# A change to a kernel

A Trainium2 kernel in Tile. Each change is traced through the code before it is run; then its result is given, and at the end why.

## The inputs

From the reference program:

~~~python
D_MODEL = 1024
BATCH = 1
SEQ = 256
DEPTH = 2
HEAD_DIM = 64
N_Q_HEADS = 16
N_KV_HEADS = 4
GROUP = N_Q_HEADS // N_KV_HEADS
WINDOW = 128
BLOCK = 128
ROT_DIM = HEAD_DIM // 4
ROPE_THETA = 500000.0
Q_WIDTH = N_Q_HEADS * HEAD_DIM
KV_WIDTH = N_KV_HEADS * HEAD_DIM
D_RNN = 1024
RNN_BLOCKS = 16
RNN_BW = D_RNN // RNN_BLOCKS
CONV_WIDTH = 4
LRU_C = 8.0
POOL_WINDOWS = (2, 4, 8, 16)
N_POOL_GROUPS = len(POOL_WINDOWS)
D_POOL = 1024
POOL_GW = D_POOL // N_POOL_GROUPS
N_BRANCHES = 3
D_FF = 4 * D_MODEL
EPS = 1e-6
NEG_INF = -1e30
D_IN = Q_WIDTH + 2 * KV_WIDTH + 2 * D_RNN + D_POOL + N_BRANCHES * D_MODEL
SPLITS = tuple(np.cumsum([Q_WIDTH, KV_WIDTH, KV_WIDTH, D_RNN, D_RNN, D_POOL]).tolist())
kernel_name = "hybrid_swa_rglru_pool_gated_block"
_drawn_inputs = setup_inputs
def setup_inputs(seed: int = 0) -> dict:
    key = jax.random.key(seed)
    ks = jax.random.split(key, 24)
    f32 = jnp.float32
    def nrm(k, shape, fan_in):
        return jax.random.normal(k, shape, f32) * (fan_in ** -0.5)
    def gain(k, shape):
        return 1.0 + 0.05 * jax.random.normal(k, shape, f32)
    L = DEPTH
    a0 = jax.random.uniform(ks[11], (L, D_RNN), f32, 0.9, 0.999)
    return {
        "x": jax.random.normal(ks[0], (BATCH, SEQ, D_MODEL), f32),
        "norm_mix_pre": gain(ks[1], (L, D_MODEL)),
        "norm_mix_post": gain(ks[2], (L, D_MODEL)),
        "w_in": nrm(ks[3], (L, D_MODEL, D_IN), D_MODEL),
        "attn_sinks": 0.5 * jax.random.normal(ks[4], (L, N_Q_HEADS), f32),
        "w_attn_br": nrm(ks[5], (L, Q_WIDTH, D_MODEL), Q_WIDTH),
        "conv_w": nrm(ks[6], (L, CONV_WIDTH, D_RNN), CONV_WIDTH),
        "conv_b": 0.01 * jax.random.normal(ks[7], (L, D_RNN), f32),
        "w_rg_a": nrm(ks[8], (L, RNN_BLOCKS, RNN_BW, RNN_BW), RNN_BW),
        "b_rg_a": 0.01 * jax.random.normal(ks[9], (L, D_RNN), f32),
        "w_rg_i": nrm(ks[10], (L, RNN_BLOCKS, RNN_BW, RNN_BW), RNN_BW),
        "b_rg_i": 0.01 * jax.random.normal(ks[12], (L, D_RNN), f32),
        "lru_lambda": jnp.log(a0) - jnp.log1p(-a0),
        "w_rnn_br": nrm(ks[13], (L, D_RNN, D_MODEL), D_RNN),
        "w_pool_groups": nrm(ks[14], (L, N_POOL_GROUPS, POOL_GW, POOL_GW), POOL_GW),
        "pool_scale": gain(ks[15], (L, D_POOL)),
        "w_pool_br": nrm(ks[16], (L, D_POOL, D_MODEL), D_POOL),
        "w_out": nrm(ks[17], (L, D_MODEL, D_MODEL), D_MODEL),
        "norm_mlp_pre": gain(ks[18], (L, D_MODEL)),
        "norm_mlp_post": gain(ks[19], (L, D_MODEL)),
        "w_mlp_up": nrm(ks[20], (L, D_MODEL, D_FF), D_MODEL),
        "w_mlp_down": nrm(ks[21], (L, D_FF, D_MODEL), D_FF),
    }
def setup_inputs(seed=0):
    import zlib
    import numpy as np
    out = dict(_drawn_inputs(seed))
    spreads = {}
    factors = {'attn_sinks': 4.217, 'conv_b': 4.258, 'b_rg_a': 62.322, 'b_rg_i': 39.283}
    for name, (base, spread) in spreads.items():
        noise = np.random.default_rng([zlib.crc32(name.encode()), seed]).standard_normal(out[name].shape)
        drawn = base * np.exp(spread * noise) if base else spread * noise
        out[name] = __import__('jax').numpy.asarray(drawn.astype(out[name].dtype))
    for name, factor in factors.items():
        out[name] = (out[name] * factor).astype(out[name].dtype)
    return out
~~~

## The kernel

This version passes the check below. Parts that the changes do not touch are left out, as marked.

~~~python
from contextlib import ExitStack
import numpy as np
import concourse.bacc as bacc
import concourse.bass as bass
import concourse.tile as tile
from concourse import mybir
from concourse.bass_utils import run_bass_kernel_spmd
F32 = mybir.dt.float32
F32R = mybir.dt.float32r
BF16 = mybir.dt.bfloat16
AF = mybir.ActivationFunctionType
ALU = mybir.AluOpType
PSUM = bass.MemoryType.PSUM
L = 2
D = 1024
T = 256
P = 128
NC_ = 8
EPS = 1e-6
WINDOWS = (2, 4, 8, 16)
HU_COLS = 1024
HP = 200
WARM = (6, 3)
X_AFTER = {0: ((1, 0),), 1: ((0, 1), (1, 1))}
NRAW = 7
NTMP = 28
NHI = 8
MID = 1
CST = 6
ATT = (1, 5, 4, 6)
AHEAD = 2
RGD = 4
FINE = (8, 8)
PLAIN = 6
LAST = 3
UPS = (2, 1, 1, 2, 1, 1, 2, 1, 1, 1)
NBLK = 16
SQRT_2_PI = 0.7978845608028654
ORDER = (
    "pp0 gp0 pp1 pp2 gp1 pp3 yr0 yr1 pg0 pg1 yr2 yr3 bp0 bp1 "
    "xr0 ga0 xr1 xr2 ga1 xr3 ba0 ba1 gr0 gr1 br0 br1"
).split()
KV_ORDER = ((0, 0), (0, 1), (1, 0), (1, 1), (2, 0), (2, 1), (3, 0), (3, 1))
OUT_ORDER = (0, 1, 4, 5, 2, 3, 6, 7)
PG_PRE, PG_MLP, PCONVW, PCONVB, PBA, PBI, PLAM, PSCALE, PSINK = 0, 8, 16, 48, 56, 64, 72, 80, 88
NPAR = 104
def trunk(ctx, tc, x, wts, rgw, par, gpost, eye, ctab, out):
    nc = tc.nc
    V, A, PE, G = nc.vector, nc.scalar, nc.tensor, nc.gpsimd
    const = ctx.enter_context(tc.tile_pool(name="const", bufs=1))
    raws = ctx.enter_context(tc.tile_pool(name="raws", bufs=NRAW))
    his = ctx.enter_context(tc.tile_pool(name="his", bufs=NHI))
    los = ctx.enter_context(tc.tile_pool(name="los", bufs=8))
    acts = ctx.enter_context(tc.tile_pool(name="acts", bufs=2))
    tmp = ctx.enter_context(tc.tile_pool(name="tmp", bufs=NTMP))
    gpool = ctx.enter_context(tc.tile_pool(name="gpool", bufs=1))
    small = ctx.enter_context(tc.tile_pool(name="small", bufs=24))
    psum = ctx.enter_context(tc.tile_pool(name="psum", bufs=8, space=PSUM))
    def hp(fn):
        def run(*a):
            with tc.high_priority(HP):
                return fn(*a)
        return run
    def ttile(shape, dt=F32, nm="t"):
        return tmp.tile(shape, dt, tag="t", name=nm)
    def stile(n, nm="s"):
        return small.tile([P, 16], F32, tag="s", name=nm)[:, 0:n]
    def bank(shape, nm="ps"):
        return psum.tile(shape, F32, tag="b", name=nm)
    def split(hi, lo, src, scale=None):
        if scale is None:
            A.activation(hi, src, AF.Copy)
            V.tensor_tensor(out=lo, in0=src, in1=hi.bitcast(F32), op=ALU.subtract)
        else:
            A.activation(hi, src, AF.Copy, scale=scale)
            V.scalar_tensor_tensor(out=lo, in0=src, scalar=scale, in1=hi.bitcast(F32),
                                   op0=ALU.mult, op1=ALU.subtract)
    def mm3(o, lh, ll, rh, rl, start, stop, **kw):
        PE.matmul(o, lh, rh, start=start, stop=False, **kw)
        PE.matmul(o, lh, rl, start=False, stop=False, **kw)
        PE.matmul(o, ll, rh, start=False, stop=stop, **kw)
    h = const.tile([P, 2, D], F32, name="h")
    idt = const.tile([P, P], F32, name="idt")
    cst = const.tile([P, ctab.shape[1]], F32, name="cst")
    prm = const.tile([P, L, NPAR], F32, name="prm")
    nc.sync.dma_start(h[:, 0, 0:512], x[0:P, 0:512])
    nc.scalar.dma_start(idt[:], eye)
    nc.scalar.dma_start(prm[:], par)
    ident = idt[:]
    mask = cst[:, 0:256]
    rcnt = cst[:, 256:272]
    cos_t = [cst[:, 272 + 16 * i:288 + 16 * i].unsqueeze(1) for i in range(2)]
    sin_t = [cst[:, 304 + 16 * i:320 + 16 * i].unsqueeze(1) for i in range(2)]
    ept = const.tile([P, 1], F32, name="ept")
    V.memset(ept[:], EPS)
    eps = ept[:]
    sqt = const.tile([P, 1], F32, name="sqt")
    A.activation(sqt[:], eps, AF.Sqrt)
    warm = const.tile([P, 512], BF16, name="warm")
    V.memset(warm[:], 0.0)
    ones = const.tile([P, P], F32, name="ones")
    V.memset(ones[:], 1.0)
    wps = bank([P, 512])
    for i in range(WARM[0]):
        PE.matmul(wps[:], warm[:, 0:P], warm[:], start=True, stop=True)
    def warm_up(n):
        for i in range(n):
            PE.matmul(wps[:, 0:256], warm[:, 0:P], idt[:].bitcast(BF16), start=True, stop=True)
    NHU = wts.shape[0]
    st = {"load": 0, "split": 0, "use": 0}
    raw_t, hu_t = {}, {}
    nstr = NBLK - PLAIN
    pair_at = [[(l + 1) * (NHU // L) - 64 + 6 + 2 * j + 2 * (sum(UPS[:j - 1]) + 1 if j else 0) for j in range(nstr)]
               for l in range(L)]
    half = {i + 1 for at in pair_at for i in at}
    per_layer = NHU // L
    fine = {i + l * per_layer for l in range(L) for i in [*range(FINE[0]), *range(per_layer - 64, per_layer - 64 + FINE[1])]}
    def load_to(n):
        while st["load"] < min(n, NHU):
            i = st["load"]
            r = raws.tile([P, HU_COLS], F32, tag="raw", name=f"raw{i}")
            if i == 0:
                for k in range(2):
                    nc.sync.dma_start(r[:, 512 * k:512 * k + 512], wts[i][:, 512 * k:512 * k + 512])
            elif i in half:
                nc.sync.dma_start(r[:, 512:1024], wts[i][:, 512:1024])
            else:
                nc.sync.dma_start(r[:], wts[i])
            raw_t[i] = r
            for tt, part in X_AFTER.get(i, ()):
                sl = slice(512 * part, 512 * part + 512)
                nc.sync.dma_start(h[:, tt, sl], x[tt * P:(tt + 1) * P, sl])
            st["load"] += 1
    def split_to(n):
        while st["split"] < min(n, NHU):
            i = st["split"]
            load_to(i + 1)
            r = raw_t.pop(i)
            wh = his.tile([P, HU_COLS], F32R, tag="wh", name=f"wh{i}")
            wl = los.tile([P, HU_COLS], F32R, tag="wl", name=f"wl{i}")
            parts = 2 if i in fine else 1
            for k in range(parts):
                sl = slice(k * HU_COLS // parts, (k + 1) * HU_COLS // parts)
                split(wh[:, sl], wl[:, sl], r[:, sl])
            hu_t[i] = (wh, wl)
            st["split"] += 1
        load_to(n + NRAW - 1)
    def take(n):
        split_to(st["use"] + n)
        r = [hu_t.pop(st["use"] + i) for i in range(n)]
        st["use"] += n
        return r
    def ahead():
        split_to(st["use"] + AHEAD)
    clock = {"n": 0}
    due = []
    def later(d, fn):
        due.append((clock["n"] + d, fn))
    def tick():
        clock["n"] += 1
        run = [f for n, f in due if n <= clock["n"]]
        due[:] = [(n, f) for n, f in due if n > clock["n"]]
        for f in run:
            f()
    def flush():
        while due:
            tick()
    hb = const.tile([P, L, 16], F32, name="hb")
    kk = const.tile([P, L, 8], F32, name="kk")
    nk2 = const.tile([P, L, 8], F32, name="nk2")
    def channel_consts():
        V.tensor_scalar(hb[:], prm[:, :, PBA:PBA + 16], 0.5, None, op0=ALU.mult)
        lam = prm[:, :, PLAM:PLAM + 8]
        c1 = stile(16).rearrange("p (l c) -> p l c", l=L)
# ... lines 175 to 178 left out
        mx = stile(16).rearrange("p (l c) -> p l c", l=L)
        V.tensor_scalar(c1, lam, -1.0, None, op0=ALU.mult)
        V.tensor_scalar(mx, c1, 0.0, None, op0=ALU.max)
        V.tensor_tensor(out=c1, in0=c1, in1=lam, op=ALU.min)
        A.activation(e, c1, AF.Exp)
        V.tensor_scalar(s, e, 2.0, None, op0=ALU.add)
        V.reciprocal(z, s)
        V.tensor_tensor(out=s, in0=e, in1=z, op=ALU.mult)
        V.tensor_tensor(out=z, in0=s, in1=s, op=ALU.mult)
        V.tensor_scalar(q, z, 1.0 / 17, 1.0 / 15, op0=ALU.mult, op1=ALU.add)
        for n in (13, 11, 9, 7, 5, 3, 1):
            V.tensor_tensor(out=q, in0=q, in1=z, op=ALU.mult)
            V.tensor_scalar(q, q, 1.0 / n, None, op0=ALU.add)
        V.tensor_tensor(out=q, in0=q, in1=s, op=ALU.mult)
        V.scalar_tensor_tensor(out=q, in0=q, scalar=2.0, in1=mx, op0=ALU.mult, op1=ALU.add)
        V.tensor_scalar(kk[:], q, 2.0, None, op0=ALU.mult)
        V.tensor_scalar(nk2[:], q, -4.0, None, op0=ALU.mult)
    def first_features(tt, part):
        tsl = slice(tt * P, (tt + 1) * P)
        ps = bank([P, 4, P])
        for c in range(4):
            PE.transpose(ps[:, c, :], h[:, tt, (4 * part + c) * P:(4 * part + c + 1) * P], ident)
        for c0 in (0, 2):
            for c in range(c0, c0 + 2):
                gain = prm[:, 0, PG_PRE + 4 * part + c:PG_PRE + 4 * part + c + 1]
                A.activation(uh[:, 4 * part + c, tsl], ps[:, c, :], AF.Copy, scale=gain)
                V.scalar_tensor_tensor(out=ul[:, 4 * part + c, tsl], in0=ps[:, c, :], scalar=gain,
                                       in1=uh[:, 4 * part + c, tsl].bitcast(F32), op0=ALU.mult, op1=ALU.subtract)
            yield
    def to_features(tt, src, gain, hi, lo, between=None):
        tsl = slice(tt * P, (tt + 1) * P)
        banks = [bank([P, 4, P]) for _ in range(2)]
        for c in range(8):
            PE.transpose(banks[c // 4][:, c % 4, :], src[c // 4][:, (c % 4) * P:(c % 4 + 1) * P], ident)
        for half in range(2):
# ... lines 214 to 218 left out
            for c in cs:
                V.scalar_tensor_tensor(out=lo[:, c, tsl], in0=banks[half][:, c % 4, :], scalar=gain[:, c:c + 1],
                                       in1=hi[:, c, tsl].bitcast(F32), op0=ALU.mult, op1=ALU.subtract)
    def square_sum(src, acc, scale=1.0):
        junk = ttile([P, 512], nm="junk")
        A.activation(junk[:], src, AF.Square, scale=scale, accum_out=acc)
    def total(ss):
        tot = stile(1)
        V.tensor_tensor(out=tot, in0=ss[:, 0:1], in1=ss[:, 1:2], op=ALU.add)
        return tot
    def square_sums(tt, one=1.0):
        ss = stile(2)
        for i, s in enumerate(halves(tt)):
            square_sum(s, ss[:, i:i + 1], one)
        return ss
    def rsqrt2(ss, late=1):
        b = stile(1)
        V.tensor_scalar(b, ss[:, 1 - late:2 - late], 1.0 / D, EPS, op0=ALU.mult, op1=ALU.add)
        sd = stile(1)
        r = stile(1)
        A.activation(sd, ss[:, late:late + 1], AF.Sqrt, scale=1.0 / D, bias=b)
        V.reciprocal(r, sd)
        return r
    def halves(tt):
        return [h[:, tt, 0:512], h[:, tt, 512:1024]]
# ... lines 244 to 261 left out
    def new_pair(nm):
        return (acts.tile([P, NC_, T], F32R, tag="hi", name=nm + "h"),
                acts.tile([P, NC_, T], F32R, tag="lo", name=nm + "l"))
    def new_normed(nm):
        t = acts.tile([P, 2, NC_, T], F32R, tag="both", name=nm, bufs=1)
        return t[:, 0], t[:, 1], t
    def w_unit2(hus, x2):
        banks = []
        for n in range(2):
            ps = bank([P, 2, T])
            ws = [[hu[i].rearrange("p (k n) -> p k n", k=4)[:, k, n * P:(n + 1) * P] for hu in hus for k in range(4)]
                  for i in range(2)]
            for c in range(8):
                PE.matmul(ps[:], ws[0][c], x2[:, :, c, :], start=c == 0, stop=False)
            for c in range(8):
                PE.matmul(ps[:, 0, :], ws[1][c], x2[:, 0, c, :], start=False, stop=c == 7)
            banks.append(ps)
        return banks
    def joined(o, pss, first):
        for n, ps in enumerate(pss):
            A.activation(o[:, n, :], ps[:, 1, :], AF.Copy)
            V.tensor_tensor(out=o[:, n, :], in0=ps[:, 0, :], in1=o[:, n, :], op=ALU.add)
        if first:
            V.tensor_tensor(out=o, in0=o, in1=row[:].unsqueeze(1).to_broadcast([P, 2, T]), op=ALU.mult)
    def w_unit(hus, xh, xl):
        ps = bank([P, 2, T])
        for n in range(2):
            for i, (wh, wl) in enumerate(hus):
                a = wh.rearrange("p (k n) -> p k n", k=4)
                b = wl.rearrange("p (k n) -> p k n", k=4)
                for k in range(4):
                    c = 4 * i + k
                    mm3(ps[:, n, :], a[:, k, n * P:(n + 1) * P], b[:, k, n * P:(n + 1) * P],
                        xh[:, c, :], xl[:, c, :], c == 0, c == 7)
        return ps
    def s_hu(ps, hu, xh, xl, c0, tt, start, stop):
        wh, wl = hu
        a = wh.rearrange("p (k n) -> p k n", k=2)
        b = wl.rearrange("p (k n) -> p k n", k=2)
        for k in range(2):
            tsl = slice(tt * P, (tt + 1) * P)
            mm3(ps, xh[:, c0 + k, tsl], xl[:, c0 + k, tsl], a[:, k, :], b[:, k, :],
                start and k == 0, stop and k == 1)
    def by_pass(o, xh, xl, wh, wl, tt, mid=None):
        tsl = slice(tt * P, (tt + 1) * P)
        for n, (xx, ww) in enumerate(((xh, wh), (xl, wh), (xh, wl))):
            for c in range(8):
                PE.matmul(o, xx[:, c, tsl], ww[c], start=(n == 0 and c == 0), stop=(n == 2 and c == 7))
                if mid and n == 2 and c == MID:
                    mid()
    uh = ul = u2 = None
    @hp
    def mix_norm(tt):
        rstd = rsqrt2(square_sums(tt))
        u = []
        for x_ in halves(tt):
            t = ttile([P, 512], nm="un")
            V.tensor_scalar(t[:], x_, rstd, None, op0=ALU.mult)
            u.append(t)
        return u
    @hp
    def mix_features(tt, u, l):
        to_features(tt, u, prm[:, l, PG_PRE:PG_PRE + 8], uh, ul)
    uh, ul, u2 = new_normed("u")
    nrm = const.tile([P, 2, 3], F32, name="nrm")
    row = const.tile([P, T], F32, name="row")
    dgs = []
    def first_norm(tt):
        one = stile(1)
        V.tensor_scalar(one, ul[:, 7, tt * P:tt * P + 1].bitcast(F32), 1.0, 1.0, op0=ALU.max, op1=ALU.min)
        ss = square_sums(tt, one)
        r = rsqrt2(ss)
        for i, f in enumerate((1.0, 0.125, 0.5)):
            V.tensor_scalar(nrm[:, tt, i:i + 1], r, f, None, op0=ALU.mult)
        dg = ttile([P, P], nm="dg")
        V.tensor_scalar(dg[:], ident, r, None, op0=ALU.mult)
        dgs.append(dg)
    def norm_row():
        ps = bank([P, T])
        for tt in range(2):
            PE.matmul(ps[:, tt * P:(tt + 1) * P], ones[:], dgs[tt][:], start=True, stop=True)
        A.activation(row[:], ps[:], AF.Copy)
# ... lines 344 to 351 left out
    for l in range(L):
# ... lines 353 to 355 left out
        def rope(t3, tt, nh):
            x16 = t3[:, :, 0:16]
            t1 = ttile([P, nh, 16], nm="rt1")
            t2 = ttile([P, nh, 16], nm="rt2")
            V.tensor_tensor(out=t1[:], in0=x16, in1=cos_t[tt].to_broadcast([P, nh, 16]), op=ALU.mult)
            V.tensor_tensor(out=t2[:, :, 0:8], in0=t3[:, :, 8:16], in1=sin_t[tt][:, :, 0:8].to_broadcast([P, nh, 8]), op=ALU.mult)
            V.tensor_tensor(out=t2[:, :, 8:16], in0=t3[:, :, 0:8], in1=sin_t[tt][:, :, 8:16].to_broadcast([P, nh, 8]), op=ALU.mult)
            V.tensor_tensor(out=x16, in0=t1[:], in1=t2[:], op=ALU.add)
# ... lines 364 to 375 left out
        def q_first():
            pss = [bank([P, 512]) for _ in range(2)]
            for i in range(4):
                hu, = take(1)
                for tt in range(2):
                    s_hu(pss[tt][:], hu, uh, ul, 2 * i, tt, i == 0, i == 3)
                ahead()
            return [qkv_out(1, tt, pss[tt]) for tt in range(2)]
        def qkv_part(ch, tt, hus, mid=None):
            ps = bank([P, 512])
            w = [[t_.rearrange("p (k n) -> p k n", k=2)[:, k, :] for hu in hus for k in range(2) for t_ in hu[i:i + 1]]
                 for i in range(2)]
            by_pass(ps[:], uh, ul, w[0], w[1], tt, mid)
            return qkv_out(ch, tt, ps)
        def qkv_out(ch, tt, ps):
            t = ttile([P, 512], nm="qkv")
            kind = 0 if ch == 0 else 1
            A.activation(t[:], ps[:], AF.Copy, scale=(1.0, 0.125)[kind] if l else nrm[:, tt, kind:kind + 1])
            n = 4 if ch == 0 else 8
            rope(t[:, 0:n * 64].rearrange("p (h d) -> p h d", d=64), tt, n)
            tick()
            return t
        def transpose_qk(toks, c0):
            ps = bank([P, 2, T])
            for j in range(2):
                for tt in range(2):
                    PE.transpose(ps[:, j, tt * P:(tt + 1) * P], toks[tt][:, (c0 + j) * P:(c0 + j + 1) * P], ident)
            t = ttile([P, 2, T], nm="qkT")
            A.activation(t[:], ps[:], AF.Copy)
            return t
# ... lines 406 to 450 left out
            def transp():
                for kt in range(2 if blk else 1):
                    for b in range(2):
                        ps = bank([P, 4, P])
                        for g in range(4):
                            PE.transpose(ps[:, g, :], g8["p"](4 * b + g)[:, kt * P:(kt + 1) * P], ident)
                        t = ttile([P, 4, P], nm="pT")
                        A.activation(t[:], ps[:], AF.Copy)
                        g8[b, kt] = t
            def pv():
                ps = bank([P, 4, P])
                nk = 2 if blk else 1
                for kt in range(nk):
                    for b in range(2):
                        kv = 2 * a + b
                        PE.matmul(ps[b * 64:b * 64 + 64, :, :], vt[kt][:, 256 + kv * 64:256 + kv * 64 + 64],
                                  g8[b, kt][:], start=(kt == 0), stop=(kt == nk - 1))
                sl = slice(blk * P, (blk + 1) * P)
                split(ath[:, 4 * a:4 * a + 4, sl], atl[:, 4 * a:4 * a + 4, sl], ps[:])
            return [scores, transp, pv]
        ath, atl = new_pair("at")
        def q_transposes(a, toks):
            for gp in range(2):
                qT[a, gp] = transpose_qk(toks, 2 * gp)
# ... lines 475 to 558 left out
        def rnn_tail(j, t, av, v):
            A.activation(t[:], t[:], AF.Sqrt, scale=0.25)
            V.tensor_tensor(out=v[:], in0=v[:], in1=t[:], op=ALU.mult)
            for n in range(2):
                V.tensor_tensor_scan(v[:, n, :], av[:, n, :], v[:, n, :], 0.0, ALU.mult, ALU.add)
            V.tensor_tensor(out=v[:], in0=v[:], in1=gel[j][:], op=ALU.mult)
            split(rnh[:, 2 * j:2 * j + 2, :], rnl[:, 2 * j:2 * j + 2, :], v[:], scale=0.5)
# ... lines 566 to 590 left out
        def unit_xr(j):
            rg = ttile([P, 2, 2, P], nm="rg")
# ... lines 593 to 598 left out
            xp = ttile([P, 2, 272], nm="xr")
            nc.gpsimd.memset(xp[:, :, 0:3], 0.0)
            joined(xp[:, :, 3:259], pss, l == 0)
            xc = ttile([P, 2, T], nm="xc")
# ... lines 603 to 612 left out
            xcl = ttile([P, 2, T], F32R, nm="xcl")
            split(xch[:], xcl[:], xc[:])
            later(RGD, lambda j=j, rgs=(rgh, rgl), xs=(xc, xch, xcl): rnn_gates(j, rgs, xs))
        def t_unit(xh, xl, nh):
            ps = [bank([P, 512]) for _ in range(2)]
            for i in range(4):
                hu, = take(1)
                for tt in range(2):
                    s_hu(ps[tt][:], hu, xh, xl, 2 * i, tt, i == 0, i == 3)
# ... lines 622 to 627 left out
        def to_merged(nh, tt):
            ps = bank([P, 4, P])
            for i in range(4):
                PE.transpose(ps[:, i, :], merged[nh, tt][:, i * P:(i + 1) * P], ident)
            cs, tsl = slice(4 * nh, 4 * nh + 4), slice(tt * P, (tt + 1) * P)
            split(mh[:, cs, tsl], ml[:, cs, tsl], ps[:], scale=0.5)
        def gate(br, nh):
            for tt, ps in enumerate(t_unit(uh, ul, nh)):
                th = ttile([P, 512], nm="th")
                A.activation(th[:], ps[:], AF.Tanh, scale=0.5 if l else nrm[:, tt, 2:3])
                ths[br, nh, tt] = th
            ahead()
        def project(br, nh):
            for tt, ps in enumerate(t_unit(*pairs[br], nh)):
                th = ths.pop((br, nh, tt))
                if (nh, tt) not in merged:
                    merged[nh, tt] = m = ttile([P, 512], nm="mg")
                    V.scalar_tensor_tensor(out=m[:], in0=th[:], scalar=1.0, in1=ps[:], op0=ALU.add, op1=ALU.mult)
                else:
                    m = merged[nh, tt]
                    V.scalar_tensor_tensor(out=th[:], in0=th[:], scalar=1.0, in1=ps[:], op0=ALU.add, op1=ALU.mult)
                    V.tensor_tensor(out=m[:], in0=m[:], in1=th[:], op=ALU.add)
                if br == ORDER[-1][1] and nh == 0:
                    later(1, lambda tt=tt: to_merged(0, tt))
            ahead()
        for nm in ORDER:
            kind, j = nm[0:2], int(nm[2])
            if nm == "pg0":
                pmh, pml = new_pair("pm")
            elif nm == "xr0":
                rnh, rnl = new_pair("rn")
            elif nm == "b" + ORDER[-1][1] + "0":
                mh, ml = new_pair("mg")
            pairs = {"p": (pmh, pml), "a": (ath, atl), "r": (rnh, rnl)}
            if kind[0] == "g":
                gate(kind[1], j)
            elif kind[0] == "b":
                project(kind[1], j)
            else:
                {"pp": unit_pp, "pg": unit_pg, "yr": unit_yr, "xr": unit_xr}[kind](j)
        gB = gpool.tile([P, D], F32, tag="g", name="gB")
        nc.sync.dma_start(gB[:], gpost[l, 0])
        mix = [[bank([P, 512]) for _ in range(2)] for _ in range(2)]
        hus = take(8)
        uh, ul, u2 = new_normed("m")
        msq = [None, None]
        def mlp_in(tt):
            hp(to_features)(tt, halves(tt), prm[:, l, PG_MLP:PG_MLP + 8], uh, ul)
            def mean_sq():
                tot = total(square_sums(tt))
                V.tensor_scalar(tot, tot, 1.0 / D, EPS, op0=ALU.mult, op1=ALU.add)
                r2 = stile(1)
                V.reciprocal(r2, tot)
                msq[tt] = r2
            later(3 + tt, mean_sq)
        for tt in range(2):
            for n, i in enumerate(OUT_ORDER):
                if tt == 0 and n in (2, 5):
                    to_merged(1, n // 5)
                if tt == 1 and n == 6:
                    mlp_in(0)
                s_hu(mix[tt][i // 4][:], hus[i], mh, ml, 2 * (i % 4), tt, i % 4 == 0, i % 4 == 3)
            residual(tt, mix[tt], 1.0, gB)
        ahead()
        gB = gpool.tile([P, D], F32, tag="g", name="gB2")
        nc.sync.dma_start(gB[:], gpost[l, 1])
        prods, t8s = {}, {}
        zs, forms, wforms = {}, {}, {}
        def up_first():
            hus = take(4)
            w = [[t_.rearrange("p (k n) -> p k n", k=2)[:, k, :] for hu in hus for k in range(2) for t_ in hu[i:i + 1]]
                 for i in range(2)]
            toks = []
            for j in range(2):
                zs[j] = ttile([P, 2, T], nm="z")
            def hidden_T(tt):
                p2 = bank([P, 4, P])
                for j in range(4):
                    PE.transpose(p2[:, j, :], toks[tt][:, j * P:(j + 1) * P], ident)
                for j in range(2):
                    A.activation(zs[j][:, :, tt * P:(tt + 1) * P], p2[:, 2 * j:2 * j + 2, :], AF.Copy)
            for tt in range(2):
                ps = bank([P, 512])
                by_pass(ps[:], uh, ul, w[0], w[1], tt, mid=(lambda: mlp_in(1)) if tt == 0 else None)
                z = ttile([P, 512], nm="zt")
                A.activation(z[:], ps[:], AF.Relu)
                V.tensor_tensor(out=z[:], in0=z[:], in1=z[:], op=ALU.mult)
                toks.append(z)
            later(1, lambda: hidden_T(0))
            later(1, lambda: hidden_T(1))
        def up(j):
            ps = w_unit(take(2), uh, ul)
            tick()
            z = ttile([P, 2, T], nm="z")
            A.activation(z[:], ps[:], AF.Relu)
            A.activation(z[:], z[:], AF.Square)
            zs[j] = z
        def hidden_forms(j):
            z = zs.pop(j)
            a12, a22, a11, a21 = [z[:, i // 2, (i % 2) * P:(i % 2 + 1) * P] for i in range(4)]
            sm = ttile([P, 4, P], nm="sm")
            V.tensor_tensor(out=sm[:, 0, :], in0=a21, in1=a22, op=ALU.subtract)
            V.tensor_tensor(out=sm[:, 2, :], in0=a11, in1=a21, op=ALU.subtract)
            V.tensor_tensor(out=sm[:, 1, :], in0=sm[:, 0, :], in1=a11, op=ALU.subtract)
            V.tensor_tensor(out=sm[:, 3, :], in0=a12, in1=sm[:, 1, :], op=ALU.add)
            f = acts.tile([P, 2, 7, P], F32R, tag="hi", name="xf")
            zf = z.rearrange("p c t -> p (c t)")[:, 0:384]
            split(f[:, 0, 0:3, :].rearrange("p b t -> p (b t)"), f[:, 1, 0:3, :].rearrange("p b t -> p (b t)"), zf)
            split(f[:, 0, 3:7, :], f[:, 1, 3:7, :], sm[:])
            forms[j] = f
        def dma_sums(j0):
            t = acts.tile([P, 2, 2, 512], F32, tag="lo", name="dsum")
            js = range(j0, min(j0 + 2, nstr))
            for j in js:
                nc.gpsimd.dma_start(t[:, j - j0], wts[pair_at[l][j]].rearrange("p (b n) -> p b n", b=2))
            for j in js:
                nc.gpsimd.dma_start(t[:, j - j0], wts[pair_at[l][j] + 1][:, 0:512].unsqueeze(1).to_broadcast([P, 2, 512]),
                                    accum_op=ALU.add)
                t8s[j] = t[:, j - j0]
        def weight_sums(j):
            load_to(st["split"] + 2)
            assert st["split"] == pair_at[l][j]
            r0, r1 = raw_t.pop(st["split"]), raw_t.pop(st["split"] + 1)
            st["split"] += 2
            st["use"] += 2
            t12 = t8s.pop(j)
            t34 = raws.tile([P, 2, 512], F32, tag="raw", name="t34")
            w1 = (his.tile([P, HU_COLS], F32R, tag="wh", name="dh"), los.tile([P, HU_COLS], F32R, tag="wl", name="dl"))
            w4 = (ttile([P, 512], F32R, nm="bh"), ttile([P, 512], F32R, nm="bl"))
            V.tensor_tensor(out=t34[:, 0, :], in0=t12[:, 0, :], in1=r0[:, 512:1024], op=ALU.add)
            V.tensor_tensor(out=t34[:, 1, :], in0=t34[:, 0, :], in1=r1[:, 512:1024], op=ALU.add)
            split(w1[0][:], w1[1][:], r0[:])
            split(w4[0][:], w4[1][:], r1[:, 512:1024])
            wforms[j] = [w1, w4, (t12, t34)]
            load_to(st["split"] + NRAW - 2)
        def weight_forms(j):
            for t in wforms[j].pop():
                w = (his.tile([P, HU_COLS], F32R, tag="wh", name="sh"), los.tile([P, HU_COLS], F32R, tag="wl", name="sl"))
                split(w[0][:], w[1][:], t.rearrange("p b n -> p (b n)"))
                wforms[j].append(w)
        def down(j, part):
            f = forms[j]
            w1, w4, w2, w3 = wforms[j]
            lo_, up_ = slice(0, 512), slice(512, 1024)
            for p, blk, w, cs in ((1, 2, w1, up_), (3, 6, w1, lo_), (2, 0, w4, lo_), (7, 5, w2, lo_), (5, 3, w2, up_),
                                  (6, 4, w3, lo_), (4, 1, w3, up_))[part]:
                if p not in prods:
                    prods[p] = bank([P, 512], nm="pr")
                first, last = j == 0, j == nstr - 1 and p in (1, 5, 6, 7)
                mm3(prods[p][:], f[:, 0, blk, :], f[:, 1, blk, :], w[0][:, cs], w[1][:, cs], first, last)
        dma_sums(0)
        up_first()
        dma_sums(2)
        split_to(st["use"] + 2)
        up(2)
        weight_sums(0)
        split_to(st["use"] + 2)
        weight_forms(0)
        hidden_forms(0)
        nup = 3
        for j in range(nstr):
            if j % 2 and j + 3 < nstr:
                dma_sums(j + 3)
            for i in range(UPS[j]):
                up(nup)
                nup += 1
                if i == 0 and j + 1 < nstr:
                    weight_sums(j + 1)
                    hidden_forms(j + 1)
                if nup < NBLK:
                    split_to(st["use"] + 2)
                down(j, slice(0, 7) if UPS[j] == 1 else (slice(0, 4), slice(4, 7))[i])
            del forms[j], wforms[j]
            if j + 1 < nstr:
                weight_forms(j + 1)
        def hidden_split(j):
            hid = acts.tile([P, 2, 2, 2, T], F32R, tag="hi" if (j - nstr) % 4 < 2 else "lo", name="hid")
            for i in range(min(2, NBLK - j)):
                split(hid[:, 0, i], hid[:, 1, i], zs.pop(j + i)[:])
                hids[j + i] = hid[:, :, i]
        def drain():
            s1 = ttile([P, 512], nm="s1")
            A.activation(s1[:], prods[1][:], AF.Copy)
            u2, u3, u4, u5 = [ttile([P, 512], nm="us") for _ in range(4)]
            V.tensor_tensor(out=u2[:], in0=prods[6][:], in1=s1[:], op=ALU.add)
            V.tensor_tensor(out=u4[:], in0=prods[5][:], in1=u2[:], op=ALU.subtract)
            V.tensor_tensor(out=u3[:], in0=prods[7][:], in1=u2[:], op=ALU.add)
            V.tensor_tensor(out=u5[:], in0=prods[5][:], in1=u3[:], op=ALU.subtract)
            return [[s1, u4], [u3, u5]]
        def plain(j, hus, tt, nh, c0=0, c1=512):
            for k in range(2):
                wh, wl = hus[k]
                cs, tsl = slice(nh * 512 + c0, nh * 512 + c1), slice(tt * P, (tt + 1) * P)
                last_q = tt == 1 and nh == 1
                mm3(tgt[tt][nh][:, 0:c1 - c0], hids[j][:, 0, k, tsl], hids[j][:, 1, k, tsl], wh[:, cs], wl[:, cs],
                    last_q and k == 0 and (j == nstr or c1 - c0 < 512 and j == NBLK - LAST),
                    k == 1 and (j == NBLK - 1 or last_q and l + 1 == L and j == NBLK - LAST - 1))
        def last_rows(hus):
            ss = stile(4)
            pieces = ((0, 0, 512), (1, 0, 256), (1, 256, 512))
            yg = []
            @hp
            def post(n, nh, c0, c1):
                y = ttile([P, c1 - c0], nm="y")
                V.tensor_tensor(out=y[:], in0=tgt[1][nh][:, 0:c1 - c0], in1=rest[1][nh][:, c0:c1], op=ALU.add)
                junk = ttile([P, c1 - c0], nm="junk")
                A.activation(junk[:], y[:], AF.Square, scale=msq[1], accum_out=ss[:, n:n + 1])
                t = ttile([P, c1 - c0], nm="yg")
                V.scalar_tensor_tensor(out=t[:], in0=y[:], scalar=msq[1], in1=gB[:, nh * 512 + c0:nh * 512 + c1],
                                       op0=ALU.mult, op1=ALU.mult)
                yg.append(t)
                if n == 1:
                    V.tensor_tensor(out=ss[:, 3:4], in0=ss[:, 0:1], in1=ss[:, 1:2], op=ALU.add)
            @hp
            def finish():
                rs = rsqrt2(ss[:, 2:4], late=0)
                for n, q in ((0, nc.sync), (1, nc.scalar), (2, nc.sync)):
                    nh, c0, c1 = pieces[n]
                    sl = slice(nh * 512 + c0, nh * 512 + c1)
                    V.scalar_tensor_tensor(out=h[:, 1, sl], in0=yg[n][:], scalar=rs, in1=h[:, 1, sl],
                                           op0=ALU.mult, op1=ALU.add)
                    q.dma_start(out[P:T, sl], h[:, 1, sl])
            V.tensor_tensor(out=rest[1][1][:], in0=tgt[1][1][:], in1=rest[1][1][:], op=ALU.add)
            for n, (nh, c0, c1) in enumerate(pieces):
                if nh:
                    tgt[1][1] = bank([P, 512], nm="pr")
                for b in range(LAST):
                    plain(NBLK - LAST + b, hus[b], 1, nh, c0, c1)
                post(n, nh, c0, c1)
            finish()
        hids = {}
        tgt = [[prods[2], prods[3]], [prods[4], None]]
        for j in range(nstr, NBLK - LAST):
# ... lines 861 to 864 left out
            for tt in range(2):
                for nh in range(2):
                    if tgt[tt][nh] is None:
                        tgt[tt][nh] = bank([P, 512], nm="pr")
                    plain(j, hus, tt, nh)
            if j == nstr:
                rest = drain()
        for j in range(NBLK - LAST, NBLK):
            if j not in hids:
                hidden_split(j)
        hus = take(2 * LAST)
        un = []
        if l + 1 < L:
            uh, ul, u2 = new_normed("u")
        for tt in range(2):
            if tt == 1 and l + 1 == L:
                last_rows([hus[2 * b:2 * b + 2] for b in range(LAST)])
                break
            for nh in range(2):
                for b in range(LAST):
                    if tt == 1 and nh == 1 and b == LAST - 2 and l + 1 < L:
                        mix_features(0, un[0], l + 1)
                    plain(NBLK - LAST + b, hus[2 * b:2 * b + 2], tt, nh)
            ys = [rest[tt][nh] for nh in range(2)]
            for nh in range(2):
                V.tensor_tensor(out=ys[nh][:], in0=tgt[tt][nh][:], in1=ys[nh][:], op=ALU.add)
            residual(tt, ys, msq[tt], gB)
            if l + 1 < L:
                un.append(mix_norm(tt))
            else:
                for hf in range(2):
                    sl = slice(hf * 512, (hf + 1) * 512)
                    nc.sync.dma_start(out[tt * P:(tt + 1) * P, sl], h[:, tt, sl])
        ahead()
def _w_units(w):
    n = w.shape[1] // 256
    return w.reshape(2, 4, P, n, 256).transpose(3, 0, 2, 1, 4).reshape(2 * n, P, HU_COLS)
def _s_units(w):
    kh, n = w.shape[0] // 256, w.shape[1] // 512
    return w.reshape(kh, 2, P, n, 512).transpose(3, 0, 2, 1, 4).reshape(n, kh, P, HU_COLS)
def _cols(v):
    return np.asarray(v).reshape(-1, P).T
_HEADS = [8 * a + 4 * b + g for a in range(2) for g in range(4) for b in range(2)]
def _constants():
    c = np.zeros((P, 336), np.float32)
    q, k = np.arange(P)[:, None], np.arange(T)[None, :]
    c[:, 0:256] = np.where((k <= q + P) & (k > q), 0.0, -1e30)
    c[:, 256:272] = (1.0 / np.arange(1, 17)).astype(np.float32)
    inv = np.float32(500000.0) ** (-np.arange(0, 16, 2, dtype=np.float32) / np.float32(16))
    ang = np.arange(T, dtype=np.float32)[:, None] * inv[None, :].astype(np.float32)
    cos, sin = np.cos(ang), np.sin(ang)
    for i in range(2):
        sl = slice(i * P, (i + 1) * P)
        c[:, 272 + 16 * i:288 + 16 * i] = np.concatenate([cos[sl], cos[sl]], 1)
        c[:, 304 + 16 * i:320 + 16 * i] = np.concatenate([-sin[sl], sin[sl]], 1)
    return c
def _layout(i):
    qc = np.concatenate([np.arange(hd * 64, hd * 64 + 64) for hd in _HEADS])
    units, rg, par, gp = [], [], [], []
    for l in range(L):
        w = i["w_in"][l]
        o = np.cumsum([0, 1024, 256, 256, 1024, 1024, 1024, 1024, 1024, 1024])
        q, kv, xr, yr, pp = w[:, :1024][:, qc], w[:, 1024:1536], w[:, o[3]:o[4]], w[:, o[4]:o[5]], w[:, o[5]:o[6]]
        ga, gr, gpl = w[:, o[6]:o[7]], w[:, o[7]:o[8]], w[:, o[8]:o[9]]
        units.append(_s_units(kv)[0])
        for u in _s_units(q):
            units.append(u)
        by = {"pg": i["w_pool_groups"][l].reshape(2, 2, 2, P, 256).transpose(0, 3, 1, 2, 4).reshape(2, 1, P, HU_COLS)}
        for nm, m in (("pp", pp), ("yr", yr), ("xr", xr)):
            by[nm] = _w_units(m).reshape(4, 2, P, HU_COLS)
        for nm, m in (("gp", gpl), ("ga", ga), ("gr", gr), ("bp", i["w_pool_br"][l]), ("ba", i["w_attn_br"][l][qc]),
                      ("br", i["w_rnn_br"][l])):
            by[nm] = _s_units(m)
        for nm in ORDER:
            units.append(by[nm[0:2]][int(nm[2])])
        for u in _s_units(i["w_out"][l]):
            units.append(u)
        up = _w_units(i["w_mlp_up"][l]).reshape(NBLK, 2, P, HU_COLS)
        dn = i["w_mlp_down"][l].reshape(NBLK, 2, P, D)
        nstr = NBLK - PLAIN
        pairs = [np.stack([np.concatenate([d[c][:, 512:], d[1 - c][:, :512]], 1) for c in range(2)]) for d in dn]
        units += [_s_units(i["w_mlp_up"][l][:, 0:512])[0], up[2], pairs[0], up[3]]
        nup = 3
        for j in range(nstr):
            for n in range(UPS[j]):
                nup += 1
                if n == 0 and j + 1 < nstr:
                    units.append(pairs[j + 1])
                if nup < NBLK:
                    units.append(up[nup])
        units += [dn[j] for j in range(nstr, NBLK)]
        blk = np.zeros((4, P, 2, 2, P), np.float32)
        for gi, nm in enumerate(("w_rg_a", "w_rg_i")):
            for b in range(16):
                c, s = b // 2, (b % 2) * 64
                blk[c // 2, s:s + 64, gi, c % 2, s:s + 64] = i[nm][l][b]
        rg.append(blk)
        par.append(np.concatenate(
            [_cols(i["norm_mix_pre"][l]), _cols(i["norm_mlp_pre"][l])]
            + [_cols(i["conv_w"][l][t]) for t in range(4)]
            + [_cols(i[n][l]) for n in ("conv_b", "b_rg_a", "b_rg_i", "lru_lambda", "pool_scale")]
            + [np.broadcast_to(i["attn_sinks"][l], (P, 16))], axis=1))
        gp.append([np.broadcast_to(i[n][l], (P, D)) for n in ("norm_mix_post", "norm_mlp_post")])
    f = np.ascontiguousarray
    return {
        "x": f(i["x"].reshape(T, D)),
        "wts": f(np.concatenate(units, 0)),
        "rgw": f(np.stack(rg)),
        "par": f(np.stack(par, 1)),
        "gpost": f(np.array(gp)),
        "eye": np.eye(P, dtype=np.float32),
        "ctab": _constants(),
    }
def kernel(**inputs):
    arrays = _layout({k: np.asarray(v) for k, v in inputs.items()})
    nc = bacc.Bacc("TRN2", target_bir_lowering=False, num_devices=1, dynamic_dma_scratch_size=1024)
    args = [nc.dram_tensor(n, a.shape, mybir.dt.from_np(a.dtype), kind="ExternalInput").ap()
            for n, a in arrays.items()]
    out = nc.dram_tensor("out", (T, D), F32, kind="ExternalOutput").ap()
    with tile.TileContext(nc) as tc, ExitStack() as ctx:
        trunk(ctx, tc, *args, out)
    r = run_bass_kernel_spmd(nc, [arrays], core_ids=[0])
    return r.results[0]["out"].reshape(1, T, D)
~~~

## The check

Each version is built for the chip and then run in the instruction-level simulator with its race detector on. The run must end, and the outputs must be finite and agree with the reference within bounds. A version can fail by a data race, a semaphore race, a deadlock, NaN or inf, wrong values, a read of memory that it has not written, or a refusal by the build. The simulator fills memory that was never written with NaN and refuses most reads of bytes that still belong to an earlier tile. Tile gives a tile its slot at its first write; tiles of one tag take their slots in the order in which the code first writes them, while other ready work may be reordered; a deadlock over slots is found when the kernel is built.

## Change 1, to the kernel above

~~~diff
--- before.py
+++ after.py
@@ -31,10 +31,11 @@
 AHEAD = 2
 RGD = 4
 FINE = (8, 8)
-PLAIN = 6
+PLAIN = 4
 LAST = 3
-UPS = (2, 1, 1, 2, 1, 1, 2, 1, 1, 1)
+UPS = (2, 1, 1, 1, 1, 1, 1, 1, 1, 1, 1, 1)
 NBLK = 16
+BATCH, SUM_AT, SUM_STEP = 2, (4, 2), 3
 SQRT_2_PI = 0.7978845608028654
 ORDER = (
     "pp0 gp0 pp1 pp2 gp1 pp3 yr0 yr1 pg0 pg1 yr2 yr3 bp0 bp1 "
@@ -44,7 +45,7 @@
 OUT_ORDER = (0, 1, 4, 5, 2, 3, 6, 7)
 PG_PRE, PG_MLP, PCONVW, PCONVB, PBA, PBI, PLAM, PSCALE, PSINK = 0, 8, 16, 48, 56, 64, 72, 80, 88
 NPAR = 104
-def trunk(ctx, tc, x, wts, rgw, par, gpost, eye, ctab, out):
+def trunk(ctx, tc, x, wts, dnw, rgw, par, gpost, eye, ctab, out):
     nc = tc.nc
     V, A, PE, G = nc.vector, nc.scalar, nc.tensor, nc.gpsimd
     const = ctx.enter_context(tc.tile_pool(name="const", bufs=1))
@@ -56,6 +57,7 @@
     gpool = ctx.enter_context(tc.tile_pool(name="gpool", bufs=1))
     small = ctx.enter_context(tc.tile_pool(name="small", bufs=24))
     psum = ctx.enter_context(tc.tile_pool(name="psum", bufs=8, space=PSUM))
+    dram = ctx.enter_context(tc.tile_pool(name="dram", bufs=1, space=bass.MemoryType.DRAM))
     def hp(fn):
         def run(*a):
             with tc.high_priority(HP):
@@ -106,26 +108,65 @@
     def warm_up(n):
         for i in range(n):
             PE.matmul(wps[:, 0:256], warm[:, 0:P], idt[:].bitcast(BF16), start=True, stop=True)
-    NHU = wts.shape[0]
+    nstr = NBLK - PLAIN
+    sums = {(l, j): dram.tile([BATCH, 2, P, HU_COLS], F32, name=f"sums{l}_{j}")
+            for l in range(L) for j in range(0, nstr, BATCH)}
+    def sums_copy(l, j0):
+        t = sums[l, j0]
+        nc.sync.dma_start(t[:, 0], dnw[l, j0:j0 + BATCH, 0])
+        nc.sync.dma_start(t[:, 1, :, 0:512], dnw[l, j0:j0 + BATCH, 0, :, 512:1024])
+        nc.sync.dma_start(t[:, 1, :, 512:1024], dnw[l, j0:j0 + BATCH, 1, :, 512:1024])
+    def sums_add(l, j0, step):
+        t = sums[l, j0]
+        for k in range(BATCH):
+            if step == 0:
+                dst = t[k, 0].rearrange("p (b n) -> p b n", b=2)
+                src = dnw[l, j0 + k, 1, :, 0:512].unsqueeze(1).to_broadcast([P, 2, 512])
+            elif step == 1:
+                dst, src = t[k, 1, :, 0:512], t[k, 0, :, 0:512]
+            else:
+                dst, src = t[k, 1, :, 512:1024], t[k, 1, :, 0:512]
+            nc.gpsimd.dma_start(dst, src, accum_op=ALU.add)
     st = {"load": 0, "split": 0, "use": 0}
     raw_t, hu_t = {}, {}
-    nstr = NBLK - PLAIN
-    pair_at = [[(l + 1) * (NHU // L) - 64 + 6 + 2 * j + 2 * (sum(UPS[:j - 1]) + 1 if j else 0) for j in range(nstr)]
-               for l in range(L)]
-    half = {i + 1 for at in pair_at for i in at}
-    per_layer = NHU // L
-    fine = {i + l * per_layer for l in range(L) for i in [*range(FINE[0]), *range(per_layer - 64, per_layer - 64 + FINE[1])]}
+    stream, fine = [], set()
+    n_w = iter(range(wts.shape[0]))
+    for l in range(L):
+        def plain_units(n):
+            stream.extend((wts[next(n_w)], HU_COLS) for _ in range(n))
+        def pair(j):
+            stream.extend([(dnw[l, j, 0], HU_COLS), (dnw[l, j, 1, :, 512:1024], 512)])
+        def sum_units(j):
+            stream.extend((sums[l, j // BATCH * BATCH][j % BATCH, i], HU_COLS) for i in range(2))
+        fine |= set(range(len(stream), len(stream) + FINE[0]))
+        plain_units(wts.shape[0] // L - 4 - 2 * (NBLK - 2) - 2 * PLAIN)
+        fine |= set(range(len(stream), len(stream) + FINE[1]))
+        plain_units(6)
+        pair(0)
+        plain_units(2)
+        sum_units(0)
+        nup = 3
+        for j in range(nstr):
+            for i in range(UPS[j]):
+                nup += 1
+                if i == 0 and j + 1 < nstr:
+                    pair(j + 1)
+                if nup < NBLK:
+                    plain_units(2)
+            if j + 1 < nstr:
+                sum_units(j + 1)
+        plain_units(2 * PLAIN)
+    NHU = len(stream)
     def load_to(n):
         while st["load"] < min(n, NHU):
             i = st["load"]
             r = raws.tile([P, HU_COLS], F32, tag="raw", name=f"raw{i}")
+            src, cols = stream[i]
             if i == 0:
                 for k in range(2):
-                    nc.sync.dma_start(r[:, 512 * k:512 * k + 512], wts[i][:, 512 * k:512 * k + 512])
-            elif i in half:
-                nc.sync.dma_start(r[:, 512:1024], wts[i][:, 512:1024])
+                    nc.sync.dma_start(r[:, 512 * k:512 * k + 512], src[:, 512 * k:512 * k + 512])
             else:
-                nc.sync.dma_start(r[:], wts[i])
+                nc.sync.dma_start(r[:, 0:cols], src)
             raw_t[i] = r
             for tt, part in X_AFTER.get(i, ()):
                 sl = slice(512 * part, 512 * part + 512)
@@ -136,11 +177,15 @@
             i = st["split"]
             load_to(i + 1)
             r = raw_t.pop(i)
-            wh = his.tile([P, HU_COLS], F32R, tag="wh", name=f"wh{i}")
-            wl = los.tile([P, HU_COLS], F32R, tag="wl", name=f"wl{i}")
+            cols = stream[i][1]
+            if cols == HU_COLS:
+                wh = his.tile([P, HU_COLS], F32R, tag="wh", name=f"wh{i}")
+                wl = los.tile([P, HU_COLS], F32R, tag="wl", name=f"wl{i}")
+            else:
+                wh, wl = ttile([P, cols], F32R, nm="bh"), ttile([P, cols], F32R, nm="bl")
             parts = 2 if i in fine else 1
             for k in range(parts):
-                sl = slice(k * HU_COLS // parts, (k + 1) * HU_COLS // parts)
+                sl = slice(k * cols // parts, (k + 1) * cols // parts)
                 split(wh[:, sl], wl[:, sl], r[:, sl])
             hu_t[i] = (wh, wl)
             st["split"] += 1
@@ -650,8 +695,15 @@
                 if br == ORDER[-1][1] and nh == 0:
                     later(1, lambda tt=tt: to_merged(0, tt))
             ahead()
-        for nm in ORDER:
+        for k, nm in enumerate(ORDER):
             kind, j = nm[0:2], int(nm[2])
+            for j0 in range(0, nstr, BATCH):
+                k0 = SUM_AT[l] + SUM_STEP * (j0 // BATCH)
+                if k == k0:
+                    sums_copy(l, j0)
+                for step in range(3):
+                    if k == k0 + 1 + step:
+                        sums_add(l, j0, step)
             if nm == "pg0":
                 pmh, pml = new_pair("pm")
             elif nm == "xr0":
@@ -691,7 +743,7 @@
         ahead()
         gB = gpool.tile([P, D], F32, tag="g", name="gB2")
         nc.sync.dma_start(gB[:], gpost[l, 1])
-        prods, t8s = {}, {}
+        prods = {}
         zs, forms, wforms = {}, {}, {}
         def up_first():
             hus = take(4)
@@ -715,8 +767,8 @@
                 toks.append(z)
             later(1, lambda: hidden_T(0))
             later(1, lambda: hidden_T(1))
-        def up(j):
-            ps = w_unit(take(2), uh, ul)
+        def up(j, hus=None):
+            ps = w_unit(hus or take(2), uh, ul)
             tick()
             z = ttile([P, 2, T], nm="z")
             A.activation(z[:], ps[:], AF.Relu)
@@ -735,36 +787,6 @@
             split(f[:, 0, 0:3, :].rearrange("p b t -> p (b t)"), f[:, 1, 0:3, :].rearrange("p b t -> p (b t)"), zf)
             split(f[:, 0, 3:7, :], f[:, 1, 3:7, :], sm[:])
             forms[j] = f
-        def dma_sums(j0):
-            t = acts.tile([P, 2, 2, 512], F32, tag="lo", name="dsum")
-            js = range(j0, min(j0 + 2, nstr))
-            for j in js:
-                nc.gpsimd.dma_start(t[:, j - j0], wts[pair_at[l][j]].rearrange("p (b n) -> p b n", b=2))
-            for j in js:
-                nc.gpsimd.dma_start(t[:, j - j0], wts[pair_at[l][j] + 1][:, 0:512].unsqueeze(1).to_broadcast([P, 2, 512]),
-                                    accum_op=ALU.add)
-                t8s[j] = t[:, j - j0]
-        def weight_sums(j):
-            load_to(st["split"] + 2)
-            assert st["split"] == pair_at[l][j]
-            r0, r1 = raw_t.pop(st["split"]), raw_t.pop(st["split"] + 1)
-            st["split"] += 2
-            st["use"] += 2
-            t12 = t8s.pop(j)
-            t34 = raws.tile([P, 2, 512], F32, tag="raw", name="t34")
-            w1 = (his.tile([P, HU_COLS], F32R, tag="wh", name="dh"), los.tile([P, HU_COLS], F32R, tag="wl", name="dl"))
-            w4 = (ttile([P, 512], F32R, nm="bh"), ttile([P, 512], F32R, nm="bl"))
-            V.tensor_tensor(out=t34[:, 0, :], in0=t12[:, 0, :], in1=r0[:, 512:1024], op=ALU.add)
-            V.tensor_tensor(out=t34[:, 1, :], in0=t34[:, 0, :], in1=r1[:, 512:1024], op=ALU.add)
-            split(w1[0][:], w1[1][:], r0[:])
-            split(w4[0][:], w4[1][:], r1[:, 512:1024])
-            wforms[j] = [w1, w4, (t12, t34)]
-            load_to(st["split"] + NRAW - 2)
-        def weight_forms(j):
-            for t in wforms[j].pop():
-                w = (his.tile([P, HU_COLS], F32R, tag="wh", name="sh"), los.tile([P, HU_COLS], F32R, tag="wl", name="sl"))
-                split(w[0][:], w[1][:], t.rearrange("p b n -> p (b n)"))
-                wforms[j].append(w)
         def down(j, part):
             f = forms[j]
             w1, w4, w2, w3 = wforms[j]
@@ -775,31 +797,27 @@
                     prods[p] = bank([P, 512], nm="pr")
                 first, last = j == 0, j == nstr - 1 and p in (1, 5, 6, 7)
                 mm3(prods[p][:], f[:, 0, blk, :], f[:, 1, blk, :], w[0][:, cs], w[1][:, cs], first, last)
-        dma_sums(0)
         up_first()
-        dma_sums(2)
         split_to(st["use"] + 2)
         up(2)
-        weight_sums(0)
-        split_to(st["use"] + 2)
-        weight_forms(0)
+        wforms[0] = take(2)
+        next_up = take(2)
+        wforms[0] += take(2)
         hidden_forms(0)
         nup = 3
         for j in range(nstr):
-            if j % 2 and j + 3 < nstr:
-                dma_sums(j + 3)
             for i in range(UPS[j]):
-                up(nup)
+                up(nup, next_up)
                 nup += 1
                 if i == 0 and j + 1 < nstr:
-                    weight_sums(j + 1)
+                    wforms[j + 1] = take(2)
                     hidden_forms(j + 1)
                 if nup < NBLK:
-                    split_to(st["use"] + 2)
+                    next_up = take(2)
                 down(j, slice(0, 7) if UPS[j] == 1 else (slice(0, 4), slice(4, 7))[i])
             del forms[j], wforms[j]
             if j + 1 < nstr:
-                weight_forms(j + 1)
+                wforms[j + 1] += take(2)
         def hidden_split(j):
             hid = acts.tile([P, 2, 2, 2, T], F32R, tag="hi" if (j - nstr) % 4 < 2 else "lo", name="hid")
             for i in range(min(2, NBLK - j)):
@@ -920,7 +938,7 @@
     return c
 def _layout(i):
     qc = np.concatenate([np.arange(hd * 64, hd * 64 + 64) for hd in _HEADS])
-    units, rg, par, gp = [], [], [], []
+    units, dnw, rg, par, gp = [], [], [], [], []
     for l in range(L):
         w = i["w_in"][l]
         o = np.cumsum([0, 1024, 256, 256, 1024, 1024, 1024, 1024, 1024, 1024])
@@ -943,15 +961,8 @@
         dn = i["w_mlp_down"][l].reshape(NBLK, 2, P, D)
         nstr = NBLK - PLAIN
         pairs = [np.stack([np.concatenate([d[c][:, 512:], d[1 - c][:, :512]], 1) for c in range(2)]) for d in dn]
-        units += [_s_units(i["w_mlp_up"][l][:, 0:512])[0], up[2], pairs[0], up[3]]
-        nup = 3
-        for j in range(nstr):
-            for n in range(UPS[j]):
-                nup += 1
-                if n == 0 and j + 1 < nstr:
-                    units.append(pairs[j + 1])
-                if nup < NBLK:
-                    units.append(up[nup])
+        units += [_s_units(i["w_mlp_up"][l][:, 0:512])[0], *up[2:]]
+        dnw.append(pairs[:nstr])
         units += [dn[j] for j in range(nstr, NBLK)]
         blk = np.zeros((4, P, 2, 2, P), np.float32)
         for gi, nm in enumerate(("w_rg_a", "w_rg_i")):
@@ -969,6 +980,7 @@
     return {
         "x": f(i["x"].reshape(T, D)),
         "wts": f(np.concatenate(units, 0)),
+        "dnw": f(np.array(dnw)),
         "rgw": f(np.stack(rg)),
         "par": f(np.stack(par, 1)),
         "gpost": f(np.array(gp)),
~~~

### Trace

1. Hunks in order.
 - Constants: PLAIN 6→4, UPS gets 12 entries, and BATCH, SUM_AT and SUM_STEP are new.
 - `trunk` gains the argument `dnw`, and a DRAM pool with bufs=1 is added.
 - `sums` holds DRAM tiles [2,2,128,1024] per (l, even j). `sums_copy` runs on sync; `sums_add` runs on gpsimd with accumulate.
 - `stream`/`fine` replace `pair_at`/`half`; `load_to` reads (src, cols).
 - `split_to`: 512-column units take two "t" tiles instead of wh/wl.
 - The ORDER loop issues copies and adds.
 - `up` takes optional hus; `dma_sums`, `weight_sums` and `weight_forms` go.
 - The MLP loop uses `take(2)` for pairs, ups and sums.
 - `_layout`: `units` is shorter, and `dnw` is a new array.

2. Counts. nstr = 16-4 = 12, and UPS has 12 entries summing to 13. `nup` starts at 3: j=0 runs ups 3 and 4, j=1 runs 5, j=6 runs 10, j=11 runs 15, ending at 16. All blocks 2..15 are made, and `zs[0..1]` come from `up_first`.

3. Does the stream order match the takes? Stream for the MLP: 6 plain, pair(0), 2 plain, sum_units(0). Kernel: `take(4)`, `up(2)` takes 2, `wforms[0] = take(2)`, `next_up = take(2)`, `wforms[0] += take(2)`. These agree. In the loop at j=0, i=0: pair(1), then 2 plain with nup=4; kernel: pair, then next_up. At i=1: nup=5, 2 plain; kernel the same. Then sum_units(1). At j=6: pair(7), up 11, sum(7). At j=11: nup=16, so neither takes an up and no pair follows. `next_up` is then stale, but `up` is not called again. Eight plain units end both.

4. Host units. `*up[2:]` gives 14×2 = 28 units and `_s_units(...)[0]` gives 4, so 32, plus 8 for dn. The stream subtracts 4 + 28 + 8 and hands out 6 + 2 + 12×2 = 32 and then 8. These agree. `dnw` is (2,12,2,128,1024), third in the dict as in the argument list.

5. Values of the sums. Old: t12 = both halves of r0 plus r1[:, 0:512]; t34[0] = t12[0] + r0[512:]; t34[1] = t34[0] + r1[512:]. New: slab 0 is copied from pair 0 and step 0 adds `dnw[l, j0 + k, 1, :, 0:512]` to both halves. Slab 1 starts as r0[512:] | r1[512:]; step 1 adds slab 0's first half and step 2 adds the new first half to the second. The sums are identical. `wforms` becomes [pair0, 512-wide, sum0, sum1], which unpacks as `w1, w4, w2, w3`; w4 is read only at `lo_` = 0:512, inside its width.

6. Who writes `sums` before the first read? For l=0, k0 runs 4, 7, …, 19, and the last add comes at k = 19+3 = 22; ORDER has 26 entries. For l=1 it runs 2..17 and ends at 20. The first sum unit lies after the 8 output units and 10 MLP units. `load_to` reaches six past the split point, so those loads are traced after all the adds. Three copies cover slab 0, slab 1 columns 0:512 and slab 1 columns 512:1024, so each byte is written before its add.

7. Could accumulates overtake copies or each other? The Trainium skill's DMA page says two DMAs on one engine are not ordered and an accumulate needs the earlier DMA's semaphore. Here `t` is a pool tile, and its accesses are tracked: each `sums_add` writes or reads regions that the copy or the preceding step wrote, so waits are generated for RAW and WAW. The later `nc.sync.dma_start(r[:, 0:cols], src)` reads the same tile through `sums[...]`. k=0 and k=1 touch disjoint slabs. No destination element is named twice; the step-0 broadcast is on the source only.

8. Is the accumulate legal? It is issued from gpsimd, where that skill page puts accumulating DMAs. Dtype is fp32 on both sides, and both are DRAM. Step 0 has [128,2,512] runs of 2 KiB, the shape the old accumulate had; steps 1 and 2 have 128 runs of 2 KiB. The scratch of 1024 thus meets no larger descriptor count by these shapes. DRAM slices with integer first indices are plain access patterns.

9. Do the twelve DRAM tiles share one slot? They carry no tag and bufs=1. Each has its own name, `f"sums{l}_{j}"`. The default tag is the variable name, and a dict comprehension binds none, so the explicit distinct name is the available identity, as with the `const` tiles. The printed lines favour twelve slots; a small doubt stays.

10. wh/wl slots, eight each. Live in program order at a middle trip: w[j] has 3; pair(j+1) adds 1, making 4; next_up adds 2, making 6. `down(j)` frees 3, then the sums add 2, making 5. At j=0 the second up frees 2 before the next take, so it stays at 6. Before the loop: up(2) consumed, pair 1, up 2, sums 2, making 5. No holder needs a later allocation.

11. "t" slots, 28. The 512-column pair units hold two tiles each, at most two pairs live, so 4. Pending z: after `up_first` and `up(2)` three; at j=0 with form 0 taken, up(3) and up(4) leave at most four before forms are removed; at the end zs 12..15 are four, against six before. sm and zt are transient. The MLP's peak is lower than before.

12. Raw slots: at most six loaded ahead plus the one being split, seven in all; t34 no longer takes one. The 512-column raw has only 0:512 written and only 0:512 read. In `fine`, the 512-column pair unit has two parts of 256, both inside the tile.

13. acts: forms j and j+1 fill the two "hi" slots; `hidden_split(12)` has (0)%4<2, "hi", after forms are deleted. Block 14 gives 2%4=2, "lo", free of dsum now. `hids` 13 comes with 12, and 15 with 14. Lines 861 to 864 in that loop are left out.

14. PSUM. The plain loop is range(12,13). For `last_q`, start is at j == nstr == 12, k=0; in the last layer stop is at j == 16-3-1 = 12, k=1. Start and stop lie in one block, a complete group. Products 2, 3 and 4 start at j==0 and stop at 15; 1, 5, 6 and 7 stop at j == 11. Seven product banks and one for `up` make eight; `tgt[1][1]` takes the eighth after the last up.

15. Could queues wait in a circle? sums_copy on sync waits on nothing but its own fresh slot. The gpsimd adds wait on copies, and the loads of sums wait on adds. The xp memsets on gpsimd may sit behind adds, but the adds never wait on xr. No cycle.

16. Weighing. Nothing fails on the printed lines. The riskiest new access is the sync load of a `sums` unit after three chained DRAM accumulates; its tile tracking together with the k=22 last add closes it. The residual doubts are the untagged DRAM tiles and DRAM-to-DRAM accumulation. A pass is forecast.

Verdict before the run: it passes the check (chance of passing: 83 in 100).

### Result

The version passed the check.

## Why change 1 passed

A near version deadlocked:

~~~text
DeadlockException: Deadlock detected!
Tile wh16_948 (needed by I-950, InstActivation from kernel.py::74) is waiting for a slot of tag 'wh' of pool 'his' (bufs=8); all of that tag's slots are held by wh10_924, wh11_928, wh12_932, wh13_936, wh14_940, wh15_944, wh8_916, wh9_920.
Tile raw23_174 (needed by I-175, InstDMACopy from kernel.py::169) is waiting for a slot of tag 'raw' of pool 'raws' (bufs=7); all of that tag's slots are held by raw16_160, raw17_162, raw18_164, raw19_166, raw20_168, raw21_170, raw22_172.
Tile gB2_4792 (needed by I-4793, InstDMACopy from kernel.py::745) is waiting for a slot of tag 'g' of pool 'gpool' (bufs=1); all of that tag's slots are held by gB_4615.
[cut]
~~~

From that version to this one:

~~~diff
--- before.py
+++ after.py
@@ -162,10 +162,10 @@
             i = st["load"]
             r = raws.tile([P, HU_COLS], F32, tag="raw", name=f"raw{i}")
-            src, n = stream[i]
+            src, cols = stream[i]
             if i == 0:
                 for k in range(2):
                     nc.sync.dma_start(r[:, 512 * k:512 * k + 512], src[:, 512 * k:512 * k + 512])
             else:
-                nc.sync.dma_start(r[:, 0:n], src)
+                nc.sync.dma_start(r[:, 0:cols], src)
             raw_t[i] = r
             for tt, part in X_AFTER.get(i, ()):
@@ -178,13 +178,13 @@
             load_to(i + 1)
             r = raw_t.pop(i)
-            n = stream[i][1]
-            if n == HU_COLS:
+            cols = stream[i][1]
+            if cols == HU_COLS:
                 wh = his.tile([P, HU_COLS], F32R, tag="wh", name=f"wh{i}")
                 wl = los.tile([P, HU_COLS], F32R, tag="wl", name=f"wl{i}")
             else:
-                wh, wl = ttile([P, n], F32R, nm="bh"), ttile([P, n], F32R, nm="bl")
+                wh, wl = ttile([P, cols], F32R, nm="bh"), ttile([P, cols], F32R, nm="bl")
             parts = 2 if i in fine else 1
             for k in range(parts):
-                sl = slice(k * n // parts, (k + 1) * n // parts)
+                sl = slice(k * cols // parts, (k + 1) * cols // parts)
                 split(wh[:, sl], wl[:, sl], r[:, sl])
             hu_t[i] = (wh, wl)
~~~

The place where it could most easily have broken is the pair of loops bounded by their own argument: `while st["load"] < min(n, NHU)` in `load_to` and `while st["split"] < min(n, NHU)` in `split_to`. The new unit width is unpacked inside both. `src, cols = stream[i]` and `cols = stream[i][1]` leave `n` alone, so the read-ahead stays at the requested unit count, and `load_to(n + NRAW - 1)` stays bounded.

The near version bound the width to `n`. After the first unit the limit became 1024 (later 512 for narrow units), above `NHU`, which the printed layout puts at 364. The first call therefore traced every load, and the first split call every split, ahead of the work that consumes them.

The message fits. The raw tiles are created back to back (`raw16_160` to `raw22_172`, ids two apart) with `raw23_174` waiting. The wh tiles run `wh8_916` to `wh15_944`, four apart, with `wh16_948` waiting. That the two renames cause the deadlock is firm, since no other line differs. The exact closing edge is cut, so the full cycle is only likely. The rule comes from the code's Python scoping plus Tile's slot order by first write.

The DRAM sums hold because each copy and add is traced before the sum loads, on tracked pool tiles.

On a chip. No chip run of this version is shown, and a pass in the simulator leaves that open.

The trace in hindsight. Steps 3, 10 and 12 carried the forecast: stream order, eight wh slots, seven raw slots. Steps 6, 10 and 12 assume the read-ahead bound survives, and no step checked that the new width name leaves `n` alone, the risk the near version shows.

Step 15 is false twice. "waits on nothing but its own fresh slot": the copies also queue on sync among raw loads that wait for slots. "the adds never wait on xr": for l=0 the adds at 20 to 22 are traced after the xr3 memset at 19 on the same Pool queue, so they can stand behind it. The absence of a cycle holds in the run.

Step 9's separate DRAM slots and step 8's scratch claim were guesses; the pass shows only that neither broke the build or the simulated run, not how many slots the DRAM tiles have. Step 13 noted left-out lines.

To carry over. When a change adds a local variable inside a loop whose bound is a function argument, check that the new name does not rebind that argument; in slot-limited prefetch code this can turn bounded read-ahead into a slot deadlock.
